# A change to a kernel

A Trainium2 kernel in Tile. Each change is traced through the code before it is run; then its result is given, and at the end why.

## The inputs

From the reference program:

~~~python
D_MODEL = 1024
BATCH = 1
SEQ = 256
DEPTH = 2
GRID_W = 64
CTX_LEN = 256
HEAD_DIM = 64
A_Q_HEADS = 6
A_KV_HEADS = 2
B_HEADS = 6
C_GROUPS = 4
C_WIDTH = C_GROUPS * HEAD_DIM
A_Q_W = A_Q_HEADS * HEAD_DIM
A_KV_W = A_KV_HEADS * HEAD_DIM
B_W = B_HEADS * HEAD_DIM
Q_W = A_Q_W + B_W
KV_W = 2 * A_KV_W + 2 * B_W
MIX_W = A_Q_W + B_W + C_WIDTH
PROJ_W = Q_W + KV_W + 3 * C_WIDTH
PROJ_SPLIT = (A_Q_W, Q_W, Q_W + KV_W, Q_W + KV_W + C_WIDTH, Q_W + KV_W + 2 * C_WIDTH)
KV_SPLIT = (A_KV_W, 2 * A_KV_W, 2 * A_KV_W + B_W)
Q_BLOCK = 128
WIN_R = 8
WIN_C = 16
ROPE_FREQS = HEAD_DIM // 4
ROPE_THETA = 10000.0
CONV_W = 3
FFN_DIM = 2816
N_MOD = 9
EPS = 1e-6
kernel_name = 'hybrid_parallel_heads_diffusion_block'
_drawn_inputs = setup_inputs
def setup_inputs(seed: int = 0) -> dict:
    key = jax.random.key(seed)
    ks = jax.random.split(key, 14)
    nrm = jax.random.normal
    f32 = jnp.float32
    return {
        'x': nrm(ks[0], (BATCH, SEQ, D_MODEL), f32),
        'c': nrm(ks[1], (BATCH, D_MODEL), f32),
        'ctx': nrm(ks[2], (BATCH, CTX_LEN, D_MODEL), f32),
        'c_ctx': nrm(ks[3], (D_MODEL,), f32),
        'w_ada': nrm(ks[4], (DEPTH, D_MODEL, N_MOD * D_MODEL), f32) * (0.5 * D_MODEL ** -0.5),
        'b_ada': 0.01 * nrm(ks[5], (DEPTH, N_MOD * D_MODEL), f32),
        'norm_g': 1.0 + 0.05 * nrm(ks[6], (DEPTH, 6, D_MODEL), f32),
        'w_in': nrm(ks[7], (DEPTH, D_MODEL, PROJ_W), f32) * D_MODEL ** -0.5,
        'qk_g': 1.0 + 0.05 * nrm(ks[8], (DEPTH, 2, HEAD_DIM), f32),
        'rpb': 0.1 * nrm(ks[9], (DEPTH, B_HEADS, 2 * WIN_R - 1, 2 * WIN_C - 1), f32),
        'conv_w': nrm(ks[10], (DEPTH, CONV_W, C_WIDTH), f32) * CONV_W ** -0.5,
        'w_o': nrm(ks[11], (DEPTH, MIX_W, D_MODEL), f32) * MIX_W ** -0.5,
        'ffn_wi': nrm(ks[12], (DEPTH, 2, D_MODEL, 2 * FFN_DIM), f32) * D_MODEL ** -0.5,
        'ffn_wo': nrm(ks[13], (DEPTH, 2, FFN_DIM, D_MODEL), f32) * FFN_DIM ** -0.5,
    }
def setup_inputs(seed=0):
    import zlib
    import numpy as np
    out = dict(_drawn_inputs(seed))
    spreads = {}
    factors = {'b_ada': 2.693, 'qk_g': 8.0, 'rpb': 8.0}
    for name, (base, spread) in spreads.items():
        noise = np.random.default_rng([zlib.crc32(name.encode()), seed]).standard_normal(out[name].shape)
        drawn = base * np.exp(spread * noise) if base else spread * noise
        out[name] = __import__('jax').numpy.asarray(drawn.astype(out[name].dtype))
    for name, factor in factors.items():
        out[name] = (out[name] * factor).astype(out[name].dtype)
    return out
~~~

## The kernel

This version passes the check below.

~~~python
from contextlib import ExitStack, contextmanager
import concourse.bass as bass
import concourse.tile as tile
from concourse import mybir
from concourse._compat import with_exitstack
F32 = mybir.dt.float32
F32R = mybir.dt.float32r
BF16 = mybir.dt.bfloat16
AF = mybir.ActivationFunctionType
ALU = mybir.AluOpType
AX = mybir.AxisListType
PSUM = bass.MemoryType.PSUM
DRAM = bass.MemoryType.DRAM
D = 1024
NF = 22
FGROUPS = [(0, 4), (4, 4), (8, 4), (12, 4), (16, 4), (20, 2)]
EPS = 1e-6
NEG = -1e30
@with_exitstack
def tile_hybrid_block(ctx: ExitStack, tc: tile.TileContext, xin, c2, w_ada, w_ada0, bcol, grow, gcol, win, qkg, bias_in,
                      convw, woa, wi, wo, ident, rope, out):
    nc = tc.nc
    pe, act, dve, pool, sp = nc.tensor, nc.scalar, nc.vector, nc.gpsimd, nc.sync
    const = ctx.enter_context(tc.tile_pool(name="const", bufs=1))
    stg = ctx.enter_context(tc.tile_pool(name="stg", bufs=2))
    ring = ctx.enter_context(tc.tile_pool(name="ring", bufs=8))
    upool = ctx.enter_context(tc.tile_pool(name="upool", bufs=1))
    work = ctx.enter_context(tc.tile_pool(name="work", bufs=1))
    small = ctx.enter_context(tc.tile_pool(name="small", bufs=4))
    ps_tr = ctx.enter_context(tc.tile_pool(name="ps_tr", bufs=2, space=PSUM))
    dpool = ctx.enter_context(tc.tile_pool(name="dpool", bufs=2, space=DRAM))
    I = const.tile([128, 128], F32, name="I")
    H = [const.tile([128, D], F32, name=f"H{t}") for t in range(4)]
    C2 = const.tile([128, 8, 2], F32, name="C2")
    S = const.tile([128, 8, 32], F32, name="S")
    GC = const.tile([128, 12, 8], F32, name="GC")
    ROPE = const.tile([128, 2, 2, 64], F32, name="ROPE")
    CW = const.tile([128, 2, 3, 2], F32, name="CW")
    NHALF = const.tile([128, 8], F32, name="NHALF")
    COLS = [const.tile([128, 8, 2], F32, name=f"COLS{m}") for m in range(18)]
    BC = const.tile([128, 18, 8], F32, name="BC")
    ONES = const.tile([128, 32], F32, name="ONES")
    GP = [const.tile([128, 8, 2], F32, name=f"GP{j}") for j in range(6)]
    sp.dma_start(out=C2, in_=c2)
    sp.dma_start(out=I, in_=ident)
    pool.dma_start(out=GC, in_=gcol)
    pool.dma_start(out=BC, in_=bcol)
    pool.dma_start(out=ROPE, in_=rope)
    pool.dma_start(out=CW, in_=convw)
    dve.memset(S, 0.0)
    dve.memset(NHALF, -0.5)
    dve.memset(ONES, 1.0)
    act.activation(S[:, :, 0:2], C2, AF.Silu)
    cur = {}
    @contextmanager
    def phase(name, mm_bufs, at_bufs=0, pv_bufs=0):
        with tc.tile_pool(name=name, bufs=1, reuse_waits="tile") as ph:
            with tc.tile_pool(name=name + "_ps", bufs=1, space=PSUM, reuse_waits="tile") as pp:
                cur["mm"] = lambda: pp.tile([128, 512], F32, name="mm", tag="mm", bufs=mm_bufs)
                cur["at"] = lambda: pp.tile([128, 512], F32, name="at", tag="at", bufs=at_bufs)
                cur["pv"] = lambda: pp.tile([128, 512], F32, name="pv", tag="pv", bufs=pv_bufs)
                yield ph
    def mm(out, lhsT, rhs, first, last):
        pe.matmul(out, lhsT=lhsT, rhs=rhs, start=first, stop=last)
    def load_unit(src):
        s = stg.tile([128, 1024], F32, name="stg", tag="stg")
        sp.dma_start(out=s, in_=src)
        w = ring.tile([128, 2, 1024], F32R, name="w", tag="w")
        act.copy(w[:, 0], s)
        dve.tensor_tensor(out=w[:, 1], in0=s, in1=w[:, 0].bitcast(F32), op=ALU.subtract)
        return w
    def rstd(ss, n, w=1):
        m = small.tile([128, w], F32, name="rm", tag=f"rm{w}")
        dve.tensor_scalar(out=m, in0=ss, scalar1=1.0 / n, scalar2=EPS, op0=ALU.mult, op1=ALU.add)
        r = small.tile([128, w], F32, name="rr", tag=f"rr{w}")
        pool.tensor_tensor(out=r, in0=m, in1=NHALF[:, 0:w], op=ALU.pow)
        return r
    gates = {}
    def set_cols(m, k0, nk, src):
        l, mi = divmod(m, 9)
        dve.tensor_tensor(out=COLS[m][:, k0:k0 + nk], in0=src,
                          in1=BC[:, m, k0:k0 + nk].unsqueeze(2).to_broadcast([128, nk, 2]), op=ALU.add)
        if mi % 3 == 1:
            gi = 6 * l + 2 * (mi // 3)
            dve.scalar_tensor_tensor(
                out=GP[3 * l + mi // 3][:, k0:k0 + nk], in0=COLS[m][:, k0:k0 + nk], scalar=1.0,
                in1=GC[:, gi, k0:k0 + nk].unsqueeze(2).to_broadcast([128, nk, 2]), op0=ALU.add, op1=ALU.mult)
    def ada_quarter(ph, qd):
        pb = cur["mm"]()
        p = pb[:, 0:128]
        for kp in range(4):
            s = ph.tile([128, 2, 2, 256], F32, name="adas", tag="adas", bufs=8)
            sp.dma_start(out=s.rearrange("p a b c -> p (a b c)"), in_=w_ada0[qd, kp])
            for k2 in range(2):
                kt = 2 * kp + k2
                for j in range(4):
                    mm(p[32 * j:32 * j + 32], S[:, kt], s[:, k2, j // 2, 128 * (j % 2):128 * (j % 2) + 128],
                       kt == 0, kt == 7)
        R = work.tile([128, 2, 512], F32, name="grow", tag="grow")[:, 0]
        act.copy(R[:, 0:128], p)
        pt = ps_tr.tile([128, 4, 128], F32, name="ptr", tag="ptr")
        pe.transpose(pt[:, 0], R[:, 0:128], I)
        pv = pt[:, 0].rearrange("p (m q r) -> p m q r", m=2, q=2)
        for m in range(2):
            set_cols(m, 2 * qd, 2, pv[:, m, :, 0:2])
    ada_acc = {}
    def ada_step(ph, m, kt):
        l, mi = divmod(m, 9)
        s = ph.tile([128, 1024], F32, name="adas", tag="adas", bufs=2)
        sp.dma_start(out=s, in_=w_ada[l, 128 * kt:128 * kt + 128, 1024 * mi:1024 * mi + 1024])
        if kt == 0:
            ada_acc[m] = ph.tile([128, 2, 1024], F32, name="acc", tag="acc")
        acc = ada_acc[m]
        for v in range(2):
            if m == 17 and v == 1:
                continue
            if kt == 0:
                dve.tensor_scalar(out=acc[:, v], in0=s, scalar1=S[:, kt, v:v + 1], scalar2=None, op0=ALU.mult)
            else:
                dve.scalar_tensor_tensor(out=acc[:, v], in0=s, scalar=S[:, kt, v:v + 1], in1=acc[:, v],
                                         op0=ALU.mult, op1=ALU.add)
    def ada_finish(ph, m):
        l, mi = divmod(m, 9)
        acc = ada_acc.pop(m)
        gate = mi % 3 == 2
        rows = work.tile([128, 2, 512], F32, name="grow", tag="grow")
        R = rows[:, 0]
        if gate:
            sp.dma_start(out=rows, in_=grow[3 * l + mi // 3])
        p = ps_tr.tile([128, 4, 128], F32, name="ptr", tag="ptr")
        pf = p.rearrange("p a b -> p (a b)")
        for j in range(4):
            hf, v = divmod(j, 2)
            mm(pf[32 * j:32 * j + 32], ONES, acc[:, 0 if m == 17 else v, 512 * hf:512 * hf + 512], True, True)
        if gate:
            dve.tensor_tensor(out=R, in0=pf, in1=R, op=ALU.add)
            dve.scalar_tensor_tensor(out=R, in0=R, scalar=1.0 if mi == 5 else 0.5, in1=rows[:, 1],
                                     op0=ALU.mult, op1=ALU.mult)
            dr = dpool.tile([4, 512], F32, name="dr", tag="dr")
            pool.dma_start(out=dr, in_=R.rearrange("(j r) c -> j r c", r=32)[:, 0])
            gates[m] = dr
        else:
            act.copy(R, pf)
            pt = ps_tr.tile([128, 4, 128], F32, name="ptr", tag="ptr")
            for b in range(4):
                pe.transpose(pt[:, b], R[:, 128 * b:128 * b + 128], I)
            pv = pt.rearrange("p b (h v r) -> p h b v r", h=2, v=2)
            for hf in range(2):
                set_cols(m, 4 * hf, 4, pv[:, hf, :, :, 0])
    ada_todo = []
    for m in range(2, 18):
        for kt in range(8):
            ada_todo.append((lambda ph, m=m, kt=kt: ada_step(ph, m, kt)))
        ada_todo.append((lambda ph, m=m: ada_finish(ph, m)))
    ada_done = [0]
    def ada_to(ph, n):
        while ada_done[0] < min(n, len(ada_todo)):
            ada_todo[ada_done[0]](ph)
            ada_done[0] += 1
    def load_gate(l, mi, nv):
        G = work.tile([128, 2, 1024], F32, name="G", tag="G")
        dr = gates.pop(9 * l + mi)
        for v in range(nv):
            pool.dma_start(out=G[:, v].rearrange("p (h c) -> p h c", h=2),
                           in_=bass.AP(tensor=dr.tensor, offset=dr.offset + 512 * v, ap=[[0, 128], [1024, 2], [1, 512]]))
        return G
    def sumsq(src, n):
        j = work.tile([128, 1024], BF16, name="junk", tag="junk")
        ss = small.tile([128, 1], F32, name="ss", tag="ss", bufs=12)
        act.activation(j[:, 0:n], src, AF.Square, accum_out=ss)
        return ss
    UH = upool.tile([128, 8, 512], F32R, name="Uh")
    UL = upool.tile([128, 8, 512], F32R, name="Ul")
    def new_u():
        return UH, UL
    def normed_t(t):
        r = rstd(sumsq(H[t], D), D)
        xn = work.tile([128, 1024], F32, name="xn", tag="xn")
        act.activation(xn, H[t], AF.Copy, scale=r)
        for hb in range(2):
            pt = ps_tr.tile([128, 4, 128], F32, name="ptr", tag="ptr")
            for b in range(4):
                k = 4 * hb + b
                pe.transpose(pt[:, b], xn[:, 128 * k:128 * k + 128], I)
            yield hb, pt
    def pre(t, l, j, U):
        v = 0 if t < 2 else 1
        gs = COLS[9 * l + 3 * j]
        gp = GP[3 * l + j]
        uf = work.tile([128, 8, 128], F32, name="uf", tag="uf")
        c = slice(128 * t, 128 * t + 128)
        for hb, pt in normed_t(t):
            for b in range(4):
                k = 4 * hb + b
                g, sh = gp[:, k, v:v + 1], gs[:, k, v:v + 1]
                if hb == 0:
                    act.activation(uf[:, k], pt[:, b], AF.Identity, scale=g, bias=sh)
                else:
                    dve.tensor_scalar(out=uf[:, k], in0=pt[:, b], scalar1=g, scalar2=sh, op0=ALU.mult, op1=ALU.add)
            ks = slice(4 * hb, 4 * hb + 4)
            act.copy(U[0][:, ks, c], uf[:, ks])
            dve.tensor_tensor(out=U[1][:, ks, c], in0=uf[:, ks], in1=U[0][:, ks, c].bitcast(F32), op=ALU.subtract)
    def pre_first(ph):
        U = new_u()
        XT = ph.tile([128, 8, 512], F32, name="XT", tag="XT")
        for t in (2, 3, 0, 1):
            for hb, pt in normed_t(t):
                act.copy(XT[:, 4 * hb:4 * hb + 4, 128 * t:128 * t + 128], pt)
        for qd in range(4):
            ada_quarter(ph, qd)
            uf = work.tile([128, 8, 128], F32, name="uf", tag="uf")
            uv = uf.rearrange("p (k c) t -> p k (c t)", k=2)
            ks = slice(2 * qd, 2 * qd + 2)
            for k2 in range(2):
                k = 2 * qd + k2
                for v in range(2):
                    c = slice(256 * v, 256 * v + 256)
                    dve.tensor_scalar(out=uv[:, k2, c], in0=XT[:, k, c], scalar1=GP[0][:, k, v:v + 1],
                                      scalar2=COLS[0][:, k, v:v + 1], op0=ALU.mult, op1=ALU.add)
            act.copy(U[0][:, ks], uv)
            dve.tensor_tensor(out=U[1][:, ks], in0=uv, in1=U[0][:, ks].bitcast(F32), op=ALU.subtract)
        return U
    def post(t, yg, ss0, ss1):
        ss = small.tile([128, 1], F32, name="sst", tag="sst")
        dve.tensor_tensor(out=ss, in0=ss0, in1=ss1, op=ALU.add)
        r = rstd(ss, D)
        w = D // len(yg)
        for i, y in enumerate(yg):
            h = H[t][:, w * i:w * i + w]
            dve.scalar_tensor_tensor(out=h, in0=y, scalar=r, in1=h, op0=ALU.mult, op1=ALU.add)
    def ffn(ph, l, i, U, tiles, after, ada_target, mode):
        mi = 2 if i == 0 else 8
        lo_c, n_c = 128 * min(tiles), 128 * len(tiles)
        ys, sss, acts = {}, {}, {}
        ada0 = ada_done[0]
        def load_up(fs):
            return {(f, u): load_unit(wi[l, i, f, u]) for f in fs for u in range(2)}
        def up(fs, ws, segs, c0, n):
            pss = {(f, u): cur["mm"]() for f in fs for u in range(2)}
            for k0, nk, s0, sn in segs:
                for f in fs:
                    for u in range(2):
                        w = ws[f, u]
                        po = pss[f, u][:, s0 - c0:s0 - c0 + sn]
                        for kt in range(k0, k0 + nk):
                            wh = w[:, 0, 128 * kt:128 * kt + 128]
                            wl = w[:, 1, 128 * kt:128 * kt + 128]
                            mm(po, wh, U[0][:, kt, s0:s0 + sn], kt == 0, False)
                            mm(po, wh, U[1][:, kt, s0:s0 + sn], False, False)
                            mm(po, wl, U[0][:, kt, s0:s0 + sn], False, kt == 7)
            for f in fs:
                sg = ph.tile([128, 512], F32, name="sg", tag="sg")
                act.activation(sg[:, 0:n], pss[f, 0][:, 0:n], AF.Silu)
                dve.tensor_tensor(out=sg[:, 0:n], in0=pss[f, 1][:, 0:n], in1=sg[:, 0:n], op=ALU.mult)
                if f not in acts:
                    acts[f] = ph.tile([128, 2, 512], F32R, name="a", tag="a", bufs=6)
                a = acts[f]
                c = slice(c0 - lo_c, c0 - lo_c + n)
                act.copy(a[:, 0, c], sg[:, 0:n])
                ins = dve.tensor_tensor(out=a[:, 1, c], in0=sg[:, 0:n], in1=a[:, 0, c].bitcast(F32), op=ALU.subtract)
                if c0 == lo_c and 3 <= f < 20:
                    with tc.issue_after(ins.ins):
                        ada_to(ph, ada0 + (ada_target - ada0) * (f - 2) // 17)
        def up_all(fs, mode=""):
            if mode == "k":
                segs = [(2 * qd, 2, lo_c, n_c) for qd in range(4)]
            elif mode == "tok":
                segs = [(0, 8, 256, 256), (0, 8, 0, 256)]
            else:
                segs = [(0, 8, lo_c, n_c)]
            up(fs, load_up(fs), segs, lo_c, n_c)
        def load_down(f0, nf, hf):
            return [load_unit(wo[l, i, (f0 + fp) // 2, hf]) for fp in range(0, nf, 2)]
        def down(f0, nf, wu, parts, first, last):
            for part in parts:
                ps = {x: cur["mm"]() for x in part}
                for f in range(nf):
                    for t, hf in part:
                        if hf not in wu:
                            wu[hf] = load_down(f0, nf, hf)
                        p = ps[t, hf]
                        c = 128 * t - lo_c
                        ah, al = acts[f0 + f][:, 0, c:c + 128], acts[f0 + f][:, 1, c:c + 128]
                        wh = wu[hf][f // 2][:, 0, 512 * (f % 2):512 * (f % 2) + 512]
                        wl = wu[hf][f // 2][:, 1, 512 * (f % 2):512 * (f % 2) + 512]
                        mm(p, ah, wh, f == 0, False)
                        mm(p, al, wh, False, False)
                        mm(p, ah, wl, False, f == nf - 1)
                for t, hf in part:
                    p = ps[t, hf]
                    if t not in ys:
                        ys[t] = ph.tile([128, 1024], F32, name="y", tag="y", bufs=4)
                    y = ys[t][:, 512 * hf:512 * hf + 512]
                    if first:
                        act.copy(y, p)
                    else:
                        dve.tensor_tensor(out=y, in0=p, in1=y, op=ALU.add)
                    if last:
                        sss[t, hf] = sumsq(y, 512)
                        dve.tensor_tensor(out=y, in0=y, in1=G[0][:, 0 if t < 2 else 1, 512 * hf:512 * hf + 512], op=ALU.mult)
                        if hf == 1:
                            post(t, [ys[t]], sss[t, 0], sss[t, 1])
                            after(t)
        G = []
        up_all([0, 1, 2], mode)
        up_all([3])
        for g, (f0, nf) in enumerate(FGROUPS[:-1]):
            f1 = f0 + nf
            if f1 < 20:
                up_all([f1, f1 + 1])
            elif len(tiles) == 4:
                wup = load_up([20, 21])
                up([20, 21], wup, [(0, 8, 256, 256)], 256, 256)
            else:
                up_all([20, 21])
            down(f0, nf, {}, [[(t, hf)] for hf in range(2) for t in tiles], g == 0, False)
            if f1 < 20:
                up_all([f1 + 2, f1 + 3])
        G.append(load_gate(l, mi, 1 if len(tiles) == 2 else 2))
        wu = {}
        if len(tiles) == 4:
            down(20, 2, wu, [[(2, 0), (2, 1)], [(3, 0), (3, 1)]], False, True)
            up([20, 21], wup, [(0, 8, 0, 256)], 0, 256)
            down(20, 2, wu, [[(t, hf) for t in (0, 1) for hf in range(2)]], False, True)
        else:
            down(20, 2, wu, [[(0, 0), (0, 1)], [(1, 0), (1, 1)]], False, True)
    def mixer(ph, l, U, after):
        full = l == 0
        order = (2, 3, 0, 1)
        GT = ph.tile([128, 8, 64], F32, name="GT", tag="GT")
        for h0, nh, row in ((0, 6, 2 * l), (6, 2, 2 * l + 1)):
            sp.dma_start(out=GT[:, h0:h0 + nh],
                         in_=bass.AP(tensor=qkg.tensor, offset=qkg.offset + 64 * row, ap=[[0, 128], [0, nh], [1, 64]]))
        dve.tensor_scalar(out=GT[:, 0:6], in0=GT[:, 0:6], scalar1=0.125, scalar2=None, op0=ALU.mult)
        V = ph.tile([128, 4, 512], F32, name="V", tag="V")
        QK = ph.tile([128, 4, 512], F32, name="QK", tag="QK")
        KB = ph.tile([128, 3, 512], F32, name="KB", tag="KB")
        QB = ph.tile([128, 3, 512], F32, name="QB", tag="QB")
        def tm_block(u0, t, ws, c0=0):
            p = cur["mm"]()
            c = slice(128 * t, 128 * t + 128)
            for kt in range(8):
                uh, ul = U[0][:, kt, c], U[1][:, kt, c]
                o = 512 * (kt % 2)
                wh = ws[kt // 2][:, 0, o + c0:o + 512]
                wl = ws[kt // 2][:, 1, o + c0:o + 512]
                mm(p[:, c0:512], uh, wh, kt == 0, False)
                mm(p[:, c0:512], ul, wh, False, False)
                mm(p[:, c0:512], uh, wl, False, kt == 7)
            return p
        wv = [load_unit(win[l, j]) for j in range(4)]
        wqk = [load_unit(win[l, 4 + j]) for j in range(4)]
        def token_block(t):
            p = tm_block(0, t, wv)
            act.copy(V[:, t], p)
            h0 = 0 if (full or t < 2) else 6
            nh = 8 - h0
            p = tm_block(4, t, wqk, 64 * h0)
            pv = p.rearrange("p (h d) -> p h d", d=64)[:, h0:8]
            sq = ph.tile([128, 8, 64], F32, name="sq", tag="t2", bufs=4)
            act.activation(sq[:, h0:8], pv, AF.Square)
            ss = small.tile([128, 8], F32, name="ss8", tag="ss8")
            dve.tensor_reduce(out=ss[:, 0:nh], in_=sq[:, h0:8], op=ALU.add, axis=AX.X)
            r = rstd(ss[:, 0:nh], 64, nh)
            qn = ph.tile([128, 8, 64], F32, name="qn", tag="t2", bufs=4)
            dve.tensor_tensor(out=qn[:, h0:8], in0=pv, in1=r.unsqueeze(2).to_broadcast([128, nh, 64]), op=ALU.mult)
            dve.tensor_tensor(out=qn[:, h0:8], in0=qn[:, h0:8], in1=GT[:, h0:8], op=ALU.mult)
            if t < 2:
                m1 = ph.tile([128, 8, 64], F32, name="m1", tag="t2", bufs=4)
                dve.tensor_tensor(out=m1, in0=qn, in1=ROPE[:, t, 0:1].to_broadcast([128, 8, 64]), op=ALU.mult)
                m2 = sq
                qv = qn.rearrange("p h (a s f) -> p (h a) s f", a=2, s=2)
                mv = m2.rearrange("p h (a s f) -> p (h a) s f", a=2, s=2)
                sv = ROPE[:, t, 1].rearrange("p (a s f) -> p a s f", a=2, s=2)
                for s in range(2):
                    dve.tensor_tensor(
                        out=mv[:, :, s].rearrange("p (h a) f -> p h a f", a=2),
                        in0=qv[:, :, 1 - s].rearrange("p (h a) f -> p h a f", a=2),
                        in1=sv[:, :, s].unsqueeze(1).to_broadcast([128, 8, 2, 16]), op=ALU.mult)
                dve.tensor_tensor(out=qn, in0=m1, in1=m2, op=ALU.add)
            pt = ps_tr.tile([128, 4, 128], F32, name="ptr", tag="ptr")
            j0 = h0 // 2
            for j in range(j0, 4):
                pe.transpose(pt[:, j], qn[:, 2 * j:2 * j + 2].rearrange("p h d -> p (h d)"), I)
            act.copy(QK[:, j0:4, 128 * t:128 * t + 128], pt[:, j0:4])
        def fm_tile(idx, c0, n):
            w = load_unit(win[l, idx])
            p = cur["mm"]()
            for kt in range(8):
                wh = w[:, 0, 128 * kt:128 * kt + 128]
                wl = w[:, 1, 128 * kt:128 * kt + 128]
                mm(p[:, 0:n], wh, U[0][:, kt, c0:c0 + n], kt == 0, False)
                mm(p[:, 0:n], wh, U[1][:, kt, c0:c0 + n], False, False)
                mm(p[:, 0:n], wl, U[0][:, kt, c0:c0 + n], False, kt == 7)
            return p
        nq = 512 if full else 256
        oa = work.tile([128, 2, 512], F32, name="uf", tag="uf")
        ob = ph.tile([128, 512], F32, name="ob", tag="ob")
        oc = work.tile([128, 2, 512], F32, name="xn", tag="xn")
        od = work.tile([128, 4, 256], F32, name="grow", tag="grow")
        b0 = 256 if full else 0
        O = []
        def of(mk, c):
            if mk < 2:
                return oa[:, mk, c]
            if mk == 2:
                return ob[:, c]
            if mk < 6:
                return od[:, mk - 3, c.start - b0:c.stop - b0]
            return oc[:, mk - 6, c]
        def split_o(dst, src):
            act.copy(O[0][dst], src)
            dve.tensor_tensor(out=O[1][dst], in0=src, in1=O[0][dst].bitcast(F32), op=ALU.subtract)
        def fm_b():
            for j in range(3):
                p = fm_tile(8 + j, 0, 512)
                act.copy(KB[:, j], p)
                p = fm_tile(11 + j, 0, nq)
                act.activation(QB[:, j, 0:nq], p[:, 0:nq], AF.Copy, scale=0.125)
        def fm_conv():
            for ct in range(2):
                px = fm_tile(14 + 3 * ct, 0, nq)
                cx = ph.tile([128, 512], F32, name="cx", tag="t2", bufs=4)
                act.copy(cx[:, 0:nq], px[:, 0:nq])
                pc = fm_tile(15 + 3 * ct, 0, nq)
                ns = nq // 256
                z = ph.tile([128, 2, 258], F32, name="z", tag="z")
                dve.memset(z, 0.0)
                dve.tensor_tensor(out=z[:, 0:ns, 1:257], in0=pc[:, 0:nq].rearrange("p (s t) -> p s t", t=256),
                                  in1=cx[:, 0:nq].rearrange("p (s t) -> p s t", t=256), op=ALU.mult)
                o = oc[:, ct]
                ov = o[:, 0:nq].rearrange("p (s t) -> p s t", t=256)
                dve.tensor_scalar(out=ov, in0=z[:, 0:ns, 0:256], scalar1=CW[:, l, 0, ct:ct + 1], scalar2=None,
                                  op0=ALU.mult)
                dve.scalar_tensor_tensor(out=ov, in0=z[:, 0:ns, 1:257], scalar=CW[:, l, 1, ct:ct + 1], in1=ov,
                                         op0=ALU.mult, op1=ALU.add)
                dve.scalar_tensor_tensor(out=ov, in0=z[:, 0:ns, 2:258], scalar=CW[:, l, 2, ct:ct + 1], in1=ov,
                                         op0=ALU.mult, op1=ALU.add)
                pb = fm_tile(16 + 3 * ct, 0, nq)
                dve.tensor_tensor(out=o[:, 0:nq], in0=pb[:, 0:nq], in1=o[:, 0:nq], op=ALU.mult)
        def unit(q, k, k0, nk, bias):
            p = cur["at"]()
            ps = p[:, 0:nk]
            mm(ps, q, k, True, True)
            nmx = small.tile([128, 1], F32, name="nmx", tag="nmx")
            P = ph.tile([128, 512], F32, name="P", tag="P", bufs=3)
            if bias is None:
                dve.tensor_reduce(out=nmx, in_=ps, op=ALU.max, axis=AX.X, negate=True)
                src = ps
            else:
                dve.tensor_tensor_reduce(out=P[:, 0:nk], in0=ps, in1=bias, op0=ALU.add, op1=ALU.max, scale=1.0,
                                         scalar=NEG, accum_out=nmx)
                dve.tensor_scalar(out=nmx, in0=nmx, scalar1=-1.0, scalar2=None, op0=ALU.mult)
                src = P[:, 0:nk]
            sm = small.tile([128, 1], F32, name="sm", tag="sm")
            act.activation(P[:, 0:nk], src, AF.Exp, bias=nmx, accum_out=sm)
            rs = small.tile([128, 1], F32, name="rs", tag="rs")
            dve.reciprocal(rs, sm)
            dve.tensor_scalar(out=P[:, 0:nk], in0=P[:, 0:nk], scalar1=rs, scalar2=None, op0=ALU.mult)
            pt = ps_tr.tile([128, 4, 128], F32, name="ptr", tag="ptr")
            nb = nk // 128
            for b in range(nb):
                pe.transpose(pt[:, b], P[:, 128 * b:128 * b + 128], I)
            PT = ph.tile([128, 4, 128], F32, name="PT", tag="PT", bufs=3)
            act.copy(PT[:, 0:nb], pt[:, 0:nb])
            return PT
        def pair(A, j, qt):
            lat = qt < 2
            k0, nk = (0, 512) if lat else (256, 256)
            pts = []
            for b in range(2):
                r = slice(64 * b, 64 * b + 64)
                qs = slice(128 * qt, 128 * qt + 128)
                if A:
                    pts.append(unit(QK[r, j, qs], QK[r, 3, k0:k0 + nk], k0, nk, None))
                else:
                    bias = None
                    if lat:
                        h = 2 * j + b
                        bias = ph.tile([128, 512], F32, name="bias", tag="bias", bufs=2)
                        pool.memset(bias[:, 256:512], 0.0)
                        pool.dma_start(out=bias[:, 0:256], in_=bias_in[l, h, qt])
                    pts.append(unit(QB[r, j, qs], KB[r, j, k0:k0 + nk], k0, nk, bias))
            pb = cur["pv"]()
            po = pb[:, 0:128]
            for kb in range(nk // 128):
                t = k0 // 128 + kb
                for b in range(2):
                    vc = 64 * b if A else 128 + 64 * (2 * j + b)
                    mm(po[64 * b:64 * b + 64], V[:, t, vc:vc + 64], pts[b][:, kb], kb == 0, kb == nk // 128 - 1)
            mk = j if A else 3 + j
            qs = slice(128 * qt, 128 * qt + 128)
            if O:
                split_o((slice(None), mk, qs), po)
            else:
                act.copy(of(mk, qs), po)
        def attend(A, qts):
            for j in range(3):
                for qt in qts:
                    pair(A, j, qt)
        def convert(c0, mks):
            c = slice(c0, c0 + 256)
            for mk in mks:
                split_o((slice(None), mk, c), of(mk, c))
        for t in (2, 3):
            token_block(t)
        if full:
            attend(True, (2, 3))
        for t in (0, 1):
            token_block(t)
        fm_b()
        attend(True, (0, 1))
        if full:
            attend(False, (2, 3))
            fm_conv()
            O.extend(new_u())
            convert(256, range(8))
            attend(False, (0, 1))
            convert(0, (0, 1, 2, 6, 7))
        else:
            attend(False, (0, 1))
            fm_conv()
            O.extend(new_u())
            convert(0, range(8))
        G = load_gate(l, 5, 2 if full else 1)
        wo_u = [[load_unit(woa[l, hf, kp]) for kp in range(4)] for hf in range(2)]
        for t in (order if full else (0, 1)):
            yg, sss = [], []
            for hf in range(2):
                p = cur["mm"]()
                c = slice(128 * t, 128 * t + 128)
                for k in range(8):
                    o = 512 * (k % 2)
                    w = wo_u[hf][k // 2]
                    wh, wl = w[:, 0, o:o + 512], w[:, 1, o:o + 512]
                    mm(p, O[0][:, k, c], wh, k == 0, False)
                    mm(p, O[1][:, k, c], wh, False, False)
                    mm(p, O[0][:, k, c], wl, False, k == 7)
                sss.append(sumsq(p, 512))
                y = ph.tile([128, 512], F32, name="yg", tag="t2", bufs=4)
                dve.tensor_tensor(out=y, in0=p, in1=G[:, 0 if t < 2 else 1, 512 * hf:512 * hf + 512], op=ALU.mult)
                yg.append(y)
            post(t, yg, *sss)
            after(t)
    def chain(l, j):
        box = []
        def after(t):
            if not box:
                box.append(new_u())
            pre(t, l, j, box[0])
        return box, after
    for t in (2, 3, 0, 1):
        sp.dma_start(out=H[t], in_=xin[128 * t:128 * t + 128])
    with phase("st", 6) as ph:
        U = pre_first(ph)
    order = (2, 3, 0, 1)
    box, after = chain(0, 1)
    with phase("ffn", 6) as ph:
        ffn(ph, 0, 0, U, order, after, 54, "k")
    box2, after = chain(0, 2)
    with phase("mix", 3, 2, 1) as ph:
        mixer(ph, 0, box[0], after)
    box, after = chain(1, 0)
    with phase("ffn", 6) as ph:
        ffn(ph, 0, 1, box2[0], order, after, 90, "tok")
    box2, after = chain(1, 1)
    with phase("ffn", 6) as ph:
        ffn(ph, 1, 0, box[0], order, after, 144, "tok")
    box, after = chain(1, 2)
    with phase("mix", 3, 2, 1) as ph:
        mixer(ph, 1, box2[0], after)
    def store(t):
        sp.dma_start(out=out[128 * t:128 * t + 128], in_=H[t])
    with phase("ffn", 6) as ph:
        ffn(ph, 1, 1, box[0], (0, 1), store, 144, "")
def kernel(**inputs):
    import numpy as np
    import concourse.bacc as bacc
    from concourse.bass_utils import run_bass_kernel_spmd
    a = {k: np.asarray(v) for k, v in inputs.items()}
    f32 = np.float32
    arrays = {}
    arrays["xin"] = np.concatenate([a["x"][0], a["ctx"][0]], axis=0)
    arrays["c2"] = np.stack([a["c"][0], a["c_ctx"]], axis=-1).reshape(8, 128, 2).transpose(1, 0, 2)
    arrays["w_ada"] = a["w_ada"]
    first = a["w_ada"][0, :, 0:2048].reshape(4, 2, 128, 2, 4, 256)
    arrays["w_ada0"] = first.transpose(4, 0, 2, 1, 3, 5).reshape(4, 4, 128, 1024)
    arrays["bcol"] = a["b_ada"].reshape(18, 8, 128).transpose(2, 0, 1)
    grow = np.zeros((6, 2, 2, 32, 2, 512), f32)
    for l in range(2):
        for i in range(3):
            m = 1024 * (3 * i + 2)
            grow[3 * l + i, :, :, 0, 0] = a["b_ada"][l, m:m + 1024].reshape(2, 1, 512)
            grow[3 * l + i, :, :, 0, 1] = a["norm_g"][l, 2 * i + 1].reshape(2, 1, 512)
    arrays["grow"] = grow.reshape(6, 128, 2, 512)
    arrays["gcol"] = a["norm_g"].reshape(12, 8, 128).transpose(2, 0, 1)
    w_in = a["w_in"]
    r = np.arange
    heads = [0, 3, 1, 4, 2, 5]
    cols_qk = np.concatenate([r(64 * h, 64 * h + 64) for h in heads] + [r(768, 896)])
    cols_v = np.concatenate([r(896, 1024), r(1408, 1792)])
    win = np.empty((2, 20, 128, 1024), f32)
    for l in range(2):
        for u0, cols in ((0, cols_v), (4, cols_qk)):
            win[l, u0:u0 + 4] = w_in[l][:, cols].reshape(4, 2, 128, 512).transpose(0, 2, 1, 3).reshape(4, 128, 1024)
        starts = [1024, 1152, 1280, 384, 512, 640, 1792, 2304, 2048, 1920, 2432, 2176]
        for j, c0 in enumerate(starts):
            win[l, 8 + j] = w_in[l][:, c0:c0 + 128].reshape(8, 128, 128).transpose(1, 0, 2).reshape(128, 1024)
    arrays["win"] = win
    arrays["qkg"] = a["qk_g"].reshape(4, 64)
    q = np.arange(256)
    qr, qc, kr, kc = q[:, None] // 64, q[:, None] % 64, q[None] // 64, q[None] % 64
    cs = np.clip(qc - 8, 0, 48)
    inside = (kc >= cs) & (kc < cs + 16)
    bias = a["rpb"][:, :, kr - qr + 7, np.clip(kc - qc + 15, 0, 30)]
    arrays["bias"] = np.where(inside, bias, f32(NEG)).reshape(2, 6, 2, 128, 256)
    arrays["convw"] = a["conv_w"].reshape(2, 3, 2, 128).transpose(3, 0, 1, 2)
    rows_o = np.concatenate([r(64 * h, 64 * h + 64) for h in heads] + [r(384, 1024)])
    woa = a["w_o"][:, rows_o].reshape(2, 4, 2, 128, 2, 512).transpose(0, 4, 1, 3, 2, 5)
    arrays["woa"] = woa.reshape(2, 2, 4, 128, 1024)
    wi = a["ffn_wi"].reshape(2, 2, 8, 128, 2, 22, 128).transpose(0, 1, 5, 4, 3, 2, 6)
    arrays["wi"] = wi.reshape(2, 2, 22, 2, 128, 1024)
    wo = a["ffn_wo"].reshape(2, 2, 11, 2, 128, 2, 512).transpose(0, 1, 2, 5, 4, 3, 6)
    arrays["wo"] = wo.reshape(2, 2, 11, 2, 128, 1024)
    arrays["ident"] = np.eye(128, dtype=f32)
    pos = np.arange(256)
    freq = (f32(1.0) / (f32(10000.0) ** (np.arange(16, dtype=f32) / f32(16)))).astype(f32)
    ang = np.stack([(pos // 64).astype(f32)[:, None] * freq, (pos % 64).astype(f32)[:, None] * freq], axis=1)
    cos, sin = np.cos(ang).astype(f32), np.sin(ang).astype(f32)
    tab = np.empty((256, 2, 2, 2, 16), f32)
    tab[:, 0] = cos[:, :, None, :]
    tab[:, 1, :, 0] = -sin
    tab[:, 1, :, 1] = sin
    arrays["rope"] = tab.reshape(2, 128, 2, 64).transpose(1, 0, 2, 3)
    arrays = {k: np.ascontiguousarray(v) for k, v in arrays.items()}
    nc = bacc.Bacc("TRN2", target_bir_lowering=False, num_devices=1)
    names = ["xin", "c2", "w_ada", "w_ada0", "bcol", "grow", "gcol", "win", "qkg", "bias", "convw", "woa", "wi", "wo", "ident", "rope"]
    feed, args = {}, []
    for n in names:
        v = arrays[n]
        feed[f"in_{n}_dram"] = v
        args.append(nc.dram_tensor(f"in_{n}_dram", v.shape, mybir.dt.from_np(v.dtype), kind="ExternalInput").ap())
    args.append(nc.dram_tensor("out_0_dram", (256, 1024), F32, kind="ExternalOutput").ap())
    with tile.TileContext(nc, schedule_with_timeline_sim=True) as tc:
        tile_hybrid_block(tc, *args)
    res = run_bass_kernel_spmd(nc, [feed], core_ids=[0])
    return res.results[0]["out_0_dram"].reshape(1, 256, 1024)
~~~

## The check

Each version is built for the chip and then run in the instruction-level simulator with its race detector on. The run must end, and the outputs must be finite and agree with the reference within bounds. A version can fail by a data race, a semaphore race, a deadlock, NaN or inf, wrong values, a read of memory that it has not written, or a refusal by the build. The simulator fills memory that was never written with NaN and refuses most reads of bytes that still belong to an earlier tile. Tile gives a tile its slot at its first write; tiles of one tag take their slots in the order in which the code first writes them, while other ready work may be reordered; a deadlock over slots is found when the kernel is built.

## Change 1, to the kernel above

~~~diff
--- before.py
+++ after.py
@@ -23,7 +23,7 @@
     pe, act, dve, pool, sp = nc.tensor, nc.scalar, nc.vector, nc.gpsimd, nc.sync
     const = ctx.enter_context(tc.tile_pool(name="const", bufs=1))
     stg = ctx.enter_context(tc.tile_pool(name="stg", bufs=2))
-    ring = ctx.enter_context(tc.tile_pool(name="ring", bufs=8))
+    ring = ctx.enter_context(tc.tile_pool(name="ring", bufs=1))
     upool = ctx.enter_context(tc.tile_pool(name="upool", bufs=1))
     work = ctx.enter_context(tc.tile_pool(name="work", bufs=1))
     small = ctx.enter_context(tc.tile_pool(name="small", bufs=4))
@@ -62,10 +62,16 @@
                 yield ph
     def mm(out, lhsT, rhs, first, last):
         pe.matmul(out, lhsT=lhsT, rhs=rhs, start=first, stop=last)
+    RING = [ring.tile([128, 2, 1024], F32R, name=f"W{i}") for i in range(8)]
+    slots = list(range(8))
+    def next_slot():
+        i = slots.pop(0)
+        slots.append(i)
+        return RING[i]
     def load_unit(src):
         s = stg.tile([128, 1024], F32, name="stg", tag="stg")
         sp.dma_start(out=s, in_=src)
-        w = ring.tile([128, 2, 1024], F32R, name="w", tag="w")
+        w = next_slot()
         act.copy(w[:, 0], s)
         dve.tensor_tensor(out=w[:, 1], in0=s, in1=w[:, 0].bitcast(F32), op=ALU.subtract)
         return w
@@ -333,9 +339,11 @@
                          in_=bass.AP(tensor=qkg.tensor, offset=qkg.offset + 64 * row, ap=[[0, 128], [0, nh], [1, 64]]))
         dve.tensor_scalar(out=GT[:, 0:6], in0=GT[:, 0:6], scalar1=0.125, scalar2=None, op0=ALU.mult)
         V = ph.tile([128, 4, 512], F32, name="V", tag="V")
-        QK = ph.tile([128, 4, 512], F32, name="QK", tag="QK")
-        KB = ph.tile([128, 3, 512], F32, name="KB", tag="KB")
-        QB = ph.tile([128, 3, 512], F32, name="QB", tag="QB")
+        nq = 512 if full else 256
+        AQ = ph.tile([128, 3, 2, nq], F32R, name="AQ", tag="AQ")
+        AK = ph.tile([128, 2, 512], F32R, name="AK", tag="AK")
+        AL = ph.tile([128, 512], F32R, name="AL", tag="AL")
+        R = [slice(0, 64), slice(64, 128)]
         def tm_block(u0, t, ws, c0=0):
             p = cur["mm"]()
             c = slice(128 * t, 128 * t + 128)
@@ -350,6 +358,11 @@
             return p
         wv = [load_unit(win[l, j]) for j in range(4)]
         wqk = [load_unit(win[l, 4 + j]) for j in range(4)]
+        held = [slots.pop() for _ in range(4)][::-1]
+        bl = [ph.tile([128,512],F32R,name=f"bl{x}",tag=f"bl{x}") for x in range(15)]
+        BQ = [bl[2 * j:2 * j + 2] for j in range(3)]
+        BK = [bl[6 + 2 * j:8 + 2 * j] for j in range(3)]
+        BL = bl[12:15]
         def token_block(t):
             p = tm_block(0, t, wv)
             act.copy(V[:, t], p)
@@ -382,7 +395,15 @@
             j0 = h0 // 2
             for j in range(j0, 4):
                 pe.transpose(pt[:, j], qn[:, 2 * j:2 * j + 2].rearrange("p h d -> p (h d)"), I)
-            act.copy(QK[:, j0:4, 128 * t:128 * t + 128], pt[:, j0:4])
+            c = slice(128 * t, 128 * t + 128)
+            for b in range(2):
+                if j0 == 0:
+                    act.copy(AQ[R[b], :, b, c], pt[R[b], 0:3])
+                    dve.tensor_tensor(out=AQ[R[1 - b], :, b, c], in0=pt[R[b], 0:3],
+                                      in1=AQ[R[b], :, b, c].bitcast(F32), op=ALU.subtract)
+                act.copy(AK[R[b], b, c], pt[R[b], 3])
+                dve.tensor_copy(AK[R[1 - b], b, c], AK[R[b], b, c])
+                dve.tensor_tensor(out=AL[R[b], c], in0=pt[R[b], 3], in1=AK[R[b], b, c].bitcast(F32), op=ALU.subtract)
         def fm_tile(idx, c0, n):
             w = load_unit(win[l, idx])
             p = cur["mm"]()
@@ -393,7 +414,6 @@
                 mm(p[:, 0:n], wh, U[1][:, kt, c0:c0 + n], False, False)
                 mm(p[:, 0:n], wl, U[0][:, kt, c0:c0 + n], False, kt == 7)
             return p
-        nq = 512 if full else 256
         oa = work.tile([128, 2, 512], F32, name="uf", tag="uf")
         ob = ph.tile([128, 512], F32, name="ob", tag="ob")
         oc = work.tile([128, 2, 512], F32, name="xn", tag="xn")
@@ -414,9 +434,15 @@
         def fm_b():
             for j in range(3):
                 p = fm_tile(8 + j, 0, 512)
-                act.copy(KB[:, j], p)
+                for b in range(2):
+                    act.copy(BK[j][b][R[b]], p[R[b]])
+                    dve.tensor_copy(BK[j][b][R[1 - b]], BK[j][b][R[b]])
+                    dve.tensor_tensor(out=BL[j][R[b]], in0=p[R[b]], in1=BK[j][b][R[b]].bitcast(F32), op=ALU.subtract)
                 p = fm_tile(11 + j, 0, nq)
-                act.activation(QB[:, j, 0:nq], p[:, 0:nq], AF.Copy, scale=0.125)
+                for b in range(2):
+                    act.activation(BQ[j][b][R[b], 0:nq], p[R[b], 0:nq], AF.Copy, scale=0.125)
+                    dve.scalar_tensor_tensor(out=BQ[j][b][R[1 - b], 0:nq], in0=p[R[b], 0:nq], scalar=0.125,
+                                             in1=BQ[j][b][R[b], 0:nq].bitcast(F32), op0=ALU.mult, op1=ALU.subtract)
         def fm_conv():
             for ct in range(2):
                 px = fm_tile(14 + 3 * ct, 0, nq)
@@ -438,10 +464,11 @@
                                          op0=ALU.mult, op1=ALU.add)
                 pb = fm_tile(16 + 3 * ct, 0, nq)
                 dve.tensor_tensor(out=o[:, 0:nq], in0=pb[:, 0:nq], in1=o[:, 0:nq], op=ALU.mult)
-        def unit(q, k, k0, nk, bias):
+        def unit(q, k, kl, b, nk, bias):
             p = cur["at"]()
             ps = p[:, 0:nk]
-            mm(ps, q, k, True, True)
+            mm(ps, q, k, True, False)
+            mm(ps, q[R[b]], kl[R[b]], False, True)
             nmx = small.tile([128, 1], F32, name="nmx", tag="nmx")
             P = ph.tile([128, 512], F32, name="P", tag="P", bufs=3)
             if bias is None:
@@ -469,10 +496,10 @@
             k0, nk = (0, 512) if lat else (256, 256)
             pts = []
             for b in range(2):
-                r = slice(64 * b, 64 * b + 64)
                 qs = slice(128 * qt, 128 * qt + 128)
+                ks = slice(k0, k0 + nk)
                 if A:
-                    pts.append(unit(QK[r, j, qs], QK[r, 3, k0:k0 + nk], k0, nk, None))
+                    pts.append(unit(AQ[:, j, b, qs], AK[:, b, ks], AL[:, ks], b, nk, None))
                 else:
                     bias = None
                     if lat:
@@ -480,7 +507,7 @@
                         bias = ph.tile([128, 512], F32, name="bias", tag="bias", bufs=2)
                         pool.memset(bias[:, 256:512], 0.0)
                         pool.dma_start(out=bias[:, 0:256], in_=bias_in[l, h, qt])
-                    pts.append(unit(QB[r, j, qs], KB[r, j, k0:k0 + nk], k0, nk, bias))
+                    pts.append(unit(BQ[j][b][:, qs], BK[j][b][:, ks], BL[j][:, ks], b, nk, bias))
             pb = cur["pv"]()
             po = pb[:, 0:128]
             for kb in range(nk // 128):
@@ -522,6 +549,7 @@
             fm_conv()
             O.extend(new_u())
             convert(0, range(8))
+        slots.extend(held)
         G = load_gate(l, 5, 2 if full else 1)
         wo_u = [[load_unit(woa[l, hf, kp]) for kp in range(4)] for hf in range(2)]
         for t in (order if full else (0, 1)):
~~~

### Trace

1. The diff, hunk by hunk.
   - Pool `ring` goes from `bufs=8` with one tag to `bufs=1`.
   - Eight named tiles `W0`..`W7` ([128,2,1024] F32R) and a host list `slots` replace the per-call tile in `load_unit`.
   - Mixer tiles `QK`, `KB`, `QB` go. `AQ` [128,3,2,nq], `AK` [128,2,512], `AL` [128,512] and the slices `R` come.
   - `held` pops four slots. Fifteen tiles `bl0`..`bl14` ([128,512] F32R, one tag each) come from `ph`, viewed as `BQ`, `BK`, `BL`.
   - `token_block` and `fm_b` write high/low splits into them. The `nq` line moves up.
   - `unit` issues two matmuls instead of one, and `pair` passes the new operands.
   - `slots.extend(held)` comes before `wo_u`.

2. Ring space. Eight names at 2*1024*4 = 8192 B, one buffer each, make 65536 B. The old pool was 8 buffers of 8192 B. The total is unchanged.

3. Ring order. `i = slots.pop(0)` then `slots.append(i)` is strict rotation, not a choice among free slots. In the mixer the first eight loads are `wv` (4) and then `wqk` (4). The last four list entries are then the `wqk` slots, and `slots.pop()` four times removes exactly those. `fm_tile` rotates over the four `wv` slots, whose readers Tile orders before the overwrite. Are eight distinct slots there for `wo_u`? `slots.extend(held)` restores the length to 8, and eight calls take eight different tiles. This place closes.

4. Ring in `ffn`, ordinary trip: `load_up` of two f takes four units and they are consumed by `up` at once. `load_down(f0, 4, hf)` takes two units per hf, four in all. No unit is read after eight further loads here.

5. Ring in `ffn`, last trip with `len(tiles) == 4`. `wup = load_up([20, 21])` takes four slots, say a..a+3, for (20,0), (20,1), (21,0), (21,1). `down(16, 4, {}, ...)` follows with two units per hf: a+4..a+7. Then `down(20, 2, wu, [[(2, 0), (2, 1)], ...])` loads one unit for each hf, as `range(0, 2, 2)` has one trip, and rotation hands out a and a+1. Next comes `up([20, 21], wup, [(0, 8, 0, 256)], 0, 256)`, which reads `ws[20, 0]` and `ws[20, 1]`, that is a and a+1.
   Does anything stop the overwrite? These are the same persistent tiles, so Tile only orders the new write after the earlier reads and the later read after the new write. The late `up` therefore multiplies by down-projection weights for f = 20. In the old code each `w` was a separate tile; a slot still owed to `wup` stayed held, and the new tile could take one freed by `down(16, ...)`. Finding: tokens 0..255 get wrong values in the four-tile FFN calls, on every schedule, if the program runs.

6. Mixer space, layer 0 (`nq` = 512). Bytes per partition in `ph`:
   - `GT` 2048, `V` 8192, `AQ` 3*2*512*4 = 12288, `AK` 4096, `AL` 2048.
   - `bl`: 15 * 2048 = 30720.
   - `t2`: 4 * 2048 = 8192; `ob` 2048; `z` 2*258*4 = 2064.
   - `P` 6144, `PT` 6144, `bias` 4096.
   The sum is 88080 B.

7. Pools that live alongside it.
   - `const`: 512 + 16384 + 64 + 1024 + 384 + 1024 + 48 + 32 + 1152 + 576 + 128 + 384 = 21712.
   - `stg` 8192; `ring` 65536; `upool` 32768.
   - `work`: `grow` 4096, `G` 8192, `junk` 2048, `xn` 4096, `uf` 4096, making 22528.
   - `small`: about 600 B before padding.
   These add up to about 151336 B.

8. The total in the mixer phase is about 239400 B. The Trainium skill's SBUF page gives 224 KiB = 229376 B physical per partition, about 208 KiB = 212992 B of it usable after the descriptor scratch. The sum exceeds even the physical figure by roughly 10 KB.
   Does the count fit the passing code? There `QK`+`KB`+`QB` = 8192+6144+6144 = 20480 stands in place of 49152, so `ph` is 59408 and the total is about 210740, under 212992. The FFN phase is 8192 (`adas`) + 8192 + 2048 + 24576 + 16384 = 59392, nearly the same. The old code fitted with about 2 KB spare, so the added 28672 B has nowhere to go.

9. Could the space be shared? `held` takes four ring tiles (32768 B) out of rotation, but no line writes `bl` into them: `bl = [ph.tile([128,512],F32R,name=f"bl{x}",tag=f"bl{x}") ...]` has fifteen distinct tags, and without `offset=` slots are shared only within one tag. The enclosing pools come from `ctx.enter_context` and stay open throughout. Nothing printed relieves the total.

10. Remaining places.
   - `act.copy(AK[R[b], b, c], pt[R[b], 3])`: input and output start on the same partition, and the engine may read PSUM. Legal.
   - `AQ[R[1 - b], :, b, c]` holds the low part. Its subtraction has one PSUM input and one SBUF input, within the one-PSUM-input limit.
   - In `unit`, the full matmul gives qh·kh + ql·kh because both halves of `AK` hold kh. The second adds qh·kl over partitions 64b..64b+63 into the same 2 KiB bank, with `start` False. The arithmetic is right.
   - For layer 1, `AQ` is 256 wide and is written only when `j0 == 0`, that is t < 2. In bounds.
   - `BQ[j][b][:, qs]` reads columns below `nq`, all written by `fm_b` before `attend(False, ...)`.
   - The local `R` in `mixer` hides nothing used there.

11. Weighing. Two faults stand. The overwritten `wup` units would give wrong finite values, but only in a program that is built. The mixer's SBUF total is over the memory on every schedule and is met when space is assigned, before any simulation. The forecast is that the build refuses the kernel for lack of SBUF space.

Verdict before the run: the build refuses it (chance of passing: 2 in 100).

### Result

The version was refused by the build.

~~~text
ValueError: Not enough space for pool "mix" with 86.03125 kb per partition, max_allocated=0 in MemoryType.SB. There was 58.875 kb per partition left
  Pool allocated at kernel.py:57
  line 673, in kernel: tile_hybrid_block(tc, *args)
~~~

## Trying a fix

Step 8 found it: pool "mix" asks 86.03125 kb, step 6's sum after padding, against 58.875 kb left. The fifteen `bl` tiles, 30 kb, belong in the 32 kb of `held` named in step 9. Step 5's overwritten `wup` units need reserving too.

~~~diff
--- before.py
+++ after.py
@@ -317,4 +317,5 @@
             elif len(tiles) == 4:
                 wup = load_up([20, 21])
+                kept = [slots.pop() for _ in range(4)][::-1]
                 up([20, 21], wup, [(0, 8, 256, 256)], 256, 256)
             else:
@@ -328,4 +329,5 @@
             down(20, 2, wu, [[(2, 0), (2, 1)], [(3, 0), (3, 1)]], False, True)
             up([20, 21], wup, [(0, 8, 0, 256)], 0, 256)
+            slots.extend(kept)
             down(20, 2, wu, [[(t, hf) for t in (0, 1) for hf in range(2)]], False, True)
         else:
@@ -360,5 +362,5 @@
         wqk = [load_unit(win[l, 4 + j]) for j in range(4)]
         held = [slots.pop() for _ in range(4)][::-1]
-        bl = [ph.tile([128,512],F32R,name=f"bl{x}",tag=f"bl{x}") for x in range(15)]
+        bl = [RING[held[x // 4]][:, x // 2 % 2, 512 * (x % 2):512 * (x % 2) + 512] for x in range(15)]
         BQ = [bl[2 * j:2 * j + 2] for j in range(3)]
         BK = [bl[6 + 2 * j:8 + 2 * j] for j in range(3)]
~~~

Without `bl` in `ph`, "mix" needs 56.03125 kb, under 58.875. `fm_b` writes the views after the last `wqk` read in program order, and `held` returns after the last attention. In the FFN, `kept` leaves four slots, enough for `down(16, 4, ...)` and then `down(20, 2, ...)`. The remaining risk is that the float32r score matmuls over 64 partitions hide a fault. Chance of passing: 88 in 100.

The patched version passed the check.

The run confirms that the mixer fits with `bl` cut from the held ring tiles and that outputs agree with the reference; the patched version was not run on a chip. The patch cures the fault for the check and keeps the change. While `kept` is out of rotation the tail of each four-tile FFN call loads through the other four slots. The starting kernel also leaves four there, because its `wup` tiles hold theirs until the late `up`. No run tested the `kept` lines alone, so their need rests on the recount.

## Why change 1 failed

The message supplies the rule: a pool must fit in what the open pools leave. Before the change, `QK`, `KB` and `QB` kept the mixer inside it. Step 5's fault has a second rule: order between accesses does not preserve data, so a persistent tile may be handed out again only after its last reader in program order. A separate `ring.tile` per `load_unit` call gave that protection before.

On a chip. The build refuses this version, so no program exists and nothing reaches a chip.

The trace in hindsight. Steps 6 to 9 decided it; the 88080 B of step 6 is the message's figure before 16 B of padding, likely on `z`, from 2064 to 2080 B. Step 8 is false in "The old code fitted with about 2 KB spare": with padding the old "mix" needs 59424 B of 60288 B, 864 B spare. The result settles the space doubt, and the build's stop leaves step 5 not run. Its recount holds: after `wup` and four units of `down(16, 4, ...)`, the rotation of eight reuses the tiles of `wup[20, 0]` and `wup[20, 1]`. In the patched version `kept` takes the four `wup` tiles out of rotation until the late `up` has read them, so a pass there does not show what step 5's order would have given.

To carry over. When a change adds tags, buffers or larger tiles to a pool, add up that pool in bytes against what the open pools leave, and check that memory set aside for the tiles is the memory they are allocated from. Where a rotation replaces per-call tiles, count the loads up to each tile's last reader.
